# A change to a kernel

A Trainium2 kernel in raw Bass. Each change is traced through the code before it is run; then its result is given, and at the end why.

## The inputs

From the reference program:

~~~python
D_MODEL = 1024
BATCH = 1
SEQ = 128
DEPTH = 1
DEC_BATCH = 1
DEC_SEQ = 512
PAST_LEN = 128
F32 = jnp.float32
GRID_W = 64
D_MIX = 512
A_HEADS = 8
A_HD = 64
A_LORA_W = 64
A_LORA_A = 64
A_LORA_G = 128
B_HEADS = 8
B_HD = 64
WIN_R = 8
WIN_C = 16
C_GROUP = 16
C_GROUPS = D_MIX // C_GROUP
C_STATE = 64
N_EXPERTS = 64
TOP_K = 8
N_GROUPS = 8
TOPK_GROUPS = 4
D_EXPERT = 128
D_SHARED = 128
ROUTED_SCALE = 2.5
LN_EPS = 1e-5
GN_EPS = 64e-5
NEG = -1e30
Q_BLOCK = 128
DN_ALPHA = (2 * DEPTH) ** 0.25
DN_BETA = (8 * DEPTH) ** -0.25
A_COLS = 3 * D_MIX + 2 * A_LORA_W + 2 * A_LORA_A + A_LORA_G
IN_COLS = A_COLS + 3 * D_MIX + D_MIX + 3 * D_MODEL
kernel_name = 'hybrid_rwkv7_natten_s5_moe_diffusion_step'
~~~

The reference program's inputs, by name, type and shape:

~~~text
x_prompt: float32 [1, 128, 1024]
x_sample: float32 [1, 512, 1024]
c: float32 [1, 1024]
cache_na_k: float32 [1, 1, 8, 128, 64]
cache_na_v: float32 [1, 1, 8, 128, 64]
state_rwkv: float32 [1, 1, 2, 8, 64, 64]
state_s5_re: float32 [1, 1, 2, 32, 64]
state_s5_im: float32 [1, 1, 2, 32, 64]
c_ctx: float32 [1024]
w_ada: float32 [1, 1024, 6144]
b_ada: float32 [1, 6144]
w_in: float32 [1, 1024, 7040]
rwkv_mu: float32 [1, 1920]
rwkv_w0: float32 [1, 2, 512]
rwkv_w2: float32 [1, 2, 64, 512]
rwkv_a0: float32 [1, 2, 512]
rwkv_a2: float32 [1, 2, 64, 512]
rwkv_g2: float32 [1, 128, 512]
rwkv_kk: float32 [1, 512]
rwkv_ka: float32 [1, 512]
rwkv_rk: float32 [1, 512]
rwkv_gn_g: float32 [1, 512]
rwkv_gn_b: float32 [1, 512]
na_rpb: float32 [1, 8, 15, 31]
s5_a_re: float32 [1, 2, 32, 64]
s5_a_im: float32 [1, 2, 32, 64]
s5_log_dt: float32 [1, 2, 32]
s5_b_re: float32 [1, 32, 64, 16]
s5_b_im: float32 [1, 32, 64, 16]
s5_c_re: float32 [1, 32, 16, 64]
s5_c_im: float32 [1, 32, 16, 64]
s5_d: float32 [1, 512]
s5_w_glu: float32 [1, 512, 512]
s5_b_glu: float32 [1, 512]
w_branch: float32 [1, 3, 512, 1024]
w_out: float32 [1, 1024, 1024]
ln1_g: float32 [1, 1024]
ln1_b: float32 [1, 1024]
router_w: float32 [1, 1024, 64]
router_bias: float32 [1, 64]
exp_w_gate: float32 [1, 64, 1024, 128]
exp_w_up: float32 [1, 64, 1024, 128]
exp_w_down: float32 [1, 64, 128, 1024]
sh_w_gate: float32 [1, 1024, 128]
sh_w_up: float32 [1, 1024, 128]
sh_w_down: float32 [1, 128, 1024]
ln2_g: float32 [1, 1024]
ln2_b: float32 [1, 1024]
~~~

## The kernel

This version passes the check below. Parts that the changes do not touch are left out, as marked.

~~~python
# ... lines 1 to 3 stand in the diff
from concourse.alu_op_type import AluOpType as ALU
F32 = mybir.dt.float32
F32R = mybir.dt.float32r
I32 = mybir.dt.int32
U32 = mybir.dt.uint32
ACT = mybir.ActivationFunctionType
AX = mybir.AxisListType
ds = bass.ds
P = 128
D = 1024
KT = D // P
TS, TP = 512, 128
N = TS + TP
NT = N // P
MIX = 512
MT = MIX // P
HEADS, HD = 8, 64
ACOLS = 3 * MIX + 2 * 64 + 2 * 64 + 128
RT = ACOLS // P
QCOL, KCOL, VCOL, UCOL, GCOL = ACOLS, ACOLS + MIX, ACOLS + 2 * MIX, ACOLS + 3 * MIX, ACOLS + 4 * MIX
GRID_W, WIN_C, WIN_R = 64, 16, 8
# ... lines 25 to 29 left out
E_N, E_F, TOPK = 64, 128, 8
# ... lines 31 to 33 left out
ZW = 644
# ... lines 35 to 40 left out
class Chain:
    def __init__(self, eng, sem, base=0):
        self.eng, self.sem, self.base, self.n = eng, sem, base, 0
    def __call__(self, ins):
        self.n += 1
        ins.then_inc(self.sem, 1)
        self.eng.wait_ge(self.sem, self.base + self.n)
class Mem:
    pass
def sems(nc, m, names):
    new = [nc.alloc_semaphore(name) for name in names.split()]
    m.phase_sems += new
    return new
# ... lines 54 to 62 left out
G_N, G_CH, G_ST = 32, 16, 64
GP = G_N // 2
CH = 8
NCS, NCP = TS // CH, TP // CH
# ... lines 67 to 69 left out
R_T, K_T, V_T, LW_T, LA_T, LG_T = 0, MT, 2 * MT, 3 * MT, 3 * MT + 1, 3 * MT + 2
LEVELS = 7
U_R, U_KK, U_SIG, U_KD, U_BD = 0, 1, 2, 4, 6
ZA = [K_T, K_T + 1, K_T + 2, K_T + 3, LW_T, LA_T, LG_T, V_T, V_T + 1, V_T + 2, V_T + 3, R_T, R_T + 1, R_T + 2, R_T + 3]
ZCOLS = ([t * P for t in ZA] + [KCOL + q * P for q in range(MT)] + [QCOL + q * P for q in range(MT)]
         + [UCOL + q * P for q in range(MT)])
# ... lines 76 to 81 stand in the diff
KP_TAU = {RT + 1 + q: q for q in range(MT)}
VT_TAU = {21 + t: t for t in range(NT)}
ST_TAU = 17
# ... lines 85 to 101 left out
def front_phase(nc, m, a):
    with ExitStack() as ctx:
        def sb(name, shape, dt=F32):
            return ctx.enter_context(nc.sbuf_tensor(name, shape, dt))
        def pb(name, shape):
            return ctx.enter_context(nc.psum_tensor(name, shape, F32))
        zr = sb("zr", [P, RT, ZW])
        w_ada = zr[:].rearrange("p t c -> p (t c)")[:, 0:2 * KT * 512].rearrange("p (b k n) -> p b k n", b=2, k=KT)
        hT = m.hT
        w_in = sb("w_in_sb", [P, 4, KT, P])
        ad = sb("w_ad_sb", [P, 2, KT, P])
# ... lines 113 to 118 left out
        ps_s, ps_p = pb("ps_s", [P, 2, 512]), pb("ps_p", [P, 2, 512])
        ps_ad = pb("ps_ad", [P, 512])
        px = [pb(f"ps_x{i}", [P, 512]) for i in range(3)]
        s5c = ctx.enter_context(ExitStack())
        def s5b(name, shape):
            return s5c.enter_context(nc.sbuf_tensor(name, shape, F32))
# ... lines 125 to 133 left out
        crow = s5b("s5_crow", [P, 2, 2, P])
        dt_row, dt = s5b("s5_dt_row", [P, 2, GP, 2]), s5b("s5_dt", [P, 2, GP])
# ... lines 136 to 141 stand in the diff
        kk = sb("rw_kk", [P, MT, N])
        sq, rn = sb("rw_sq", [P, 2, N]), sb("rw_rn", [P, 2, N])
        w2, a2 = sb("rw_w2", [P, MIX]), sb("rw_a2", [P, MIX])
        s_in = sb("rw_sin", [HD, 2, HEADS, HD])
        sg, bds = sb("rw_sg", [P, 4, N]), sb("rw_bd", [P, 2, N])
# ... lines 147 to 150 left out
        cm, cmT = sb("ad_cm", [P, 64]), sb("ad_cmT", [64, P])
        pc, a8 = m.pc, m.a8
# ... lines 153 to 162 stand in the diff
            nc, m, "s_p5 s_p5c s_d5 s_p5b s_p5_mm s_c5_mm s_pc s_csb s_dt s_sin s_exps s_dve5 s_pl5 s_bb s_msk0 s_msk s_vt "
            "s_at s_at_mm s_at_sb s_at_o0 s_at_o1 s_t_mm s_tm s_t_sb s_vt_out s_tt_out")
        (m.r_w, m.r_st, m.r_pool, m.r_blk, m.r_lev, m.r_st_mm, m.r_sm, m.r_act, m.r_kk, m.r_sq, m.r_n_mm, m.r_rt, m.r_dve,
         m.r_kkn, m.r_lora, m.r_mm, m.r_sg, m.r_bd, m.r_kd, m.r_v_mm, m.r_v_sb, m.r_v_o0, m.r_v_o1, m.r_o0, m.r_o1, m.r_o2,
         m.r_o3, m.r_bo0, m.r_bo1, m.r_spill, m.r_km) = sems(
            nc, m, "r_w r_st r_pool r_blk r_lev r_st_mm r_sm r_act r_kk r_sq r_n_mm r_rt r_dve r_kkn r_lora r_mm r_sg r_bd r_kd "
            "r_v_mm r_v_sb r_v_o0 r_v_o1 r_o0 r_o1 r_o2 r_o3 r_bo0 r_bo1 r_spill r_km")
        land_b, land_w, land_a = [m.s_b0, m.s_b1], [m.s_w0, m.s_w1, m.s_w2, m.s_w3], [m.s_a0, m.s_a1]
        z_out, v_out, at_out = [m.s_z_out0, m.s_z_out1], [m.s_v_out0, m.s_v_out1], [m.s_at_o0, m.s_at_o1]
        vt_out, sg_out, bd_out = [m.r_v_o0, m.r_v_o1], [m.r_o0, m.r_o1, m.r_o2, m.r_o3], [m.r_bo0, m.r_bo1]
        w_ada_t = a["w_ada"].rearrange("(k p) n -> p k n", p=P)
        def z_parts(tau):
            if tau < RT:
                return zr[:, ZA[tau], ZS:ZS + TS], zr[:, ZA[tau], ZP:ZP + TP]
            return zst[:, tau % 2, 0:TS], zst[:, tau % 2, TS:N]
# ... lines 178 to 183 stand in the diff
            for n in range(2):
                eng.wait_ge(at_out[n], 16 * 8)
        def last_z_out(tau):
            return 16 * ((tau - RT) // 2 + 1)
        def out_lora(sp, n):
            kind, f, d = lora(n)
            if kind == 0:
                sp.wait_ge(m.r_sg, n + 1)
                sp.dma_start(m.u_dram[U_SIG + d, :, f], sg[:, n % 4]).then_inc(sg_out[n % 4], 16)
            else:
                sp.wait_ge(m.r_bd, n - 7)
                sp.dma_start(m.u_dram[U_BD + d, :, f], bds[:, n % 2]).then_inc(bd_out[n % 2], 16)
                sp.wait_ge(m.r_kd, n - 7)
                sp.dma_start(m.u_dram[U_KD + d, :, f], sg[:, n % 4]).then_inc(sg_out[n % 4], 16)
        with nc.Block() as block:
            @block.sync
            def _(sp):
                def tile_in(i):
                    if i < NZ:
                        col = ZCOLS[i]
                    else:
                        col = VCOL + (i % 4) * P
                    sp.dma_start(w_in[:, i % 4], a["w_in_t"][:, :, col:col + P]).then_inc(land_w[i % 4], 16)
                def ada_in(j):
                    c0 = (2 * KT + j) * P
                    sp.dma_start(ad[:, j % 2], w_ada_t[:, :, c0:c0 + P]).then_inc(land_a[j % 2], 16)
# ... lines 210 to 216 left out
                for i in range(2, 4):
                    tile_in(i)
# ... lines 219 to 224 stand in the diff
                        sp.wait_ge(m.s_z_act, tau)
                        sp.wait_ge(m.s_z_dve, tau)
# ... lines 227 to 248 left out
                    if tau == 18:
                        sp.wait_ge(m.s_sh, RT)
                        sp.dma_start(m.u_dram[U_R], zr[:, R_T:R_T + MT, 0:N]).then_inc(m.r_spill, 16)
                    if tau == 22:
                        sp.wait_ge(m.r_kkn, MT)
# ... lines 254 to 278 stand in the diff
                             vst[:, (NT - 1) % 2].rearrange("p (h d) -> p h d", h=HEADS)).then_inc(m.s_nv_out, 16)
                sp.wait_ge(m.s_kp, 1)
                sp.dma_start(a["new_k"].rearrange("h t d -> t h d"), kp_sb[:].rearrange("p (h d) -> p h d", h=HEADS)).then_inc(m.s_kp_out, 16)
                sp.wait_ge(m.s_cmT, 1)
                sp.dma_start(m.mods_dram.rearrange("c (j i) -> j c i", i=P)[2 * KT:6 * KT], cmT[:]).then_inc(m.s_cm_out, 16)
                sp.wait_ge(z_out[0], 16 * (NZ - RT) // 2)
                sp.wait_ge(z_out[1], 16 * (NZ - RT) // 2)
# ... lines 286 to 294 left out
                sp.wait_ge(m.s_nv_out, 16)
                sp.wait_ge(m.s_kp_out, 16)
                sp.wait_ge(m.s_cm_out, 16)
            @block.gpsimd
            def _(pool):
                G = nc.gpsimd
                link = Chain(pool, m.r_pool)
# ... lines 302 to 313 left out
                for c, name in enumerate(("s5_c_re", "s5_c_im")):
                    for j in range(GP):
                        pool.dma_start(crow[(j % 8) * G_CH:(j % 8 + 1) * G_CH, c, j // 8, :].rearrange("h (e p) -> h e p", e=2),
# ... lines 317 to 326 left out
                G.memset(m.imask[:], 1.0)
                G.memset(m.neghalf[:], -0.5)
                link(G.memset(blk[:], 1.0))
                for buf, base in ((m.smask, -1), (m.imask, 0)):
# ... lines 331 to 336 left out
                G.affine_select(out=blk[:, HD:P], in_=blk[:, HD:P], compare_op=ALU.is_ge, fill=0.0, base=-HD,
                                pattern=[[0, HD]], channel_multiplier=1).then_inc(m.r_blk, 1)
                clink = Chain(pool, m.s_pl5)
# ... lines 340 to 345 left out
                for tau in range(1, RT + 1):
# ... lines 347 to 351 left out
                    G.tensor_tensor(nb[:, (tau - 1) % 2], zr[:, t, 0:ZW - 2], zr[:, t, 2:ZW], ALU.add).then_inc(m.s_nb, 1)
# ... lines 353 to 364 left out
            def _(pe):
                mm, turn = nc.tensor.matmul, nc.tensor.transpose
                def z_tile(tau):
# ... lines 368 to 373 left out
                        pe.wait_ge(m.s_ht, KT)
                    for k in range(KT):
                        if tau == 0:
                            pe.wait_ge(m.s_ht, k + 1)
                        mm(ps_s[:, b, :], w_in[:, r, k, :], hT[:, k, 0:TS], start=(k == 0), stop=(k == KT - 1))
# ... lines 379 to 390 stand in the diff
                    else:
                        pe.wait_ge(m.s_csb, 1)
                    pe.wait_ge(m.s_at, d + 1)
                    for j in range(4):
                        last = turn(px[2][:, j * P:(j + 1) * P], atd[:, c, 4 * j4 + j].rearrange("p t h -> p (t h)"), m.ident[:])
                    last.then_inc(m.s_at_mm, 1)
                def local(i, d, j4):
# ... lines 398 to 400 left out
                    for j in range(4):
                        jj = 4 * j4 + j
                        for c in range(2):
                            for e in range(2):
                                pr = slice(e * G_ST, (e + 1) * G_ST)
                                last = mm(px[e][:, j * P:(j + 1) * P], atd[pr, c, jj].rearrange("p t h -> p (t h)"),
                                          vtd[pr, c, jj].rearrange("p t h -> p (t h)"), start=(c == 0), stop=(c == 1))
                                if j == 3 and c == 1:
                                    last.then_inc(m.s_t_mm if e else m.s_tm, 1)
                def norm(f):
                    pe.wait_ge(m.r_sq, f + 1)
                    if f == 0:
                        pe.wait_ge(m.r_blk, 1)
                        pe.wait_ge(m.r_sm, 1)
                    else:
                        pe.wait_ge(m.r_rt, f)
                    mm(px[0][:], blk[:], sq[:, f % 2, 0:TS], start=True, stop=True)
                    mm(px[1][:, 0:TP], blk[:], sq[:, f % 2, TS:N], start=True, stop=True).then_inc(m.r_n_mm, 1)
                def lora_mm(n):
                    kind, f, d = lora(n)
                    wt, tile = (w2, LW_T) if kind == 0 else (a2, LA_T)
                    pr = slice(d * HD, (d + 1) * HD)
                    if n == 0:
# ... lines 424 to 433 stand in the diff
                pe.wait_ge(m.s_silu, 1)
                for i in range(16):
# ... lines 436 to 438 left out
                    for k in range(KT):
                        last = mm(ps_ad[:, 2 * i:2 * i + 2], w_ada[:, j % 2, k, c * P:(c + 1) * P], m.c_silu[:, k, :],
                                  start=(k == 0), stop=(k == KT - 1))
                    last.then_inc(m.s_ada, 1)
                    if i == 7:
                        pe.wait_ge(m.s_p5, 64)
                        turn(px[1][:, 0:P], rows[:], m.ident[:]).then_inc(m.s_p5_mm, 1)
# ... lines 446 to 448 left out
                for k in range(KT):
                    if k >= 2:
                        pe.wait_ge(m.s_ht, k - 1)
                    for t in range(NT - 1):
                        turn(px[k % 2][:, t * P:(t + 1) * P], x_sb[:, t, k * P:(k + 1) * P], m.ident[:])
                    o = px[2][:, 0:P] if k % 2 == 0 else ps_p[:, 1, 0:P]
                    turn(o, x_sb[:, NT - 1, k * P:(k + 1) * P], m.ident[:]).then_inc(m.s_xt_mm, 1)
                for tau in range(NZ):
                    z_tile(tau)
                    if tau == 0:
                        pe.wait_ge(m.s_p5c, 16 * 32)
                        for q in range(4):
                            last = turn(px[2][:, q * P:(q + 1) * P], crow[:, q // 2, q % 2, :], m.ident[:])
# ... lines 462 to 467 left out
                    if tau == ST_TAU:
                        pe.wait_ge(m.r_st, 16)
                        pe.wait_ge(m.s_t_sb, 16)
                        for d in range(2):
                            for q in range(MT):
                                last = turn(px[0][:, (d * MT + q) * HD:(d * MT + q + 1) * HD],
                                            s_in[:, d, 2 * q:2 * q + 2].rearrange("v h k -> v (h k)"), m.ident[0:HD, 0:HD])
                        last.then_inc(m.r_st_mm, 1)
# ... lines 476 to 482 stand in the diff
                        q = KP_TAU[tau]
                        if q == 0:
                            pe.wait_ge(m.s_at_sb, 16)
                        turn(px[2][:, q * P:(q + 1) * P], zst[:, (tau - 1) % 2, TS:N], m.ident[:]).then_inc(m.s_kp_mm, 1)
                    if tau in VT_TAU:
                        t = VT_TAU[tau]
                        pe.wait_ge(m.s_kp, 1)
                        if t:
                            pe.wait_ge(m.r_v_sb, t)
                        for q in range(MT):
                            last = turn(px[2][:, q * P:(q + 1) * P], zr[:, V_T + q, t * P:(t + 1) * P], m.ident[:])
                        last.then_inc(m.r_v_mm, 1)
                for i in range(NZ, NZ + NV):
                    pe.wait_ge(land_w[i % 4], 16 * (i // 4 + 1))
                for t in range(NT):
                    if t < 2:
                        pe.wait_ge(m.s_z_act, NZ)
                    else:
                        pe.wait_ge(m.s_v_sb, t - 1)
                    for k in range(KT):
# ... lines 503 to 509 stand in the diff
            @block.scalar
            def _(act):
                A = nc.scalar.activation
                for name, (c0, n) in PCOLS.items():
# ... lines 514 to 520 left out
                A(m.c_silu[:], m.pcol[:, 0:2 * KT].rearrange("p (c k) -> p k c", c=2), ACT.Silu).then_inc(m.s_silu, 1)
# ... lines 522 to 531 left out
                for k in range(KT):
                    act.wait_ge(m.s_xt_mm, k + 1)
                    A(hT[:, k, 0:TS], px[k % 2][:], ACT.Identity, scale=m.modT[:, 1, k, 0:1], bias=m.modT[:, 0, k, 0:1])
                    o = px[2][:, 0:P] if k % 2 == 0 else ps_p[:, 1, 0:P]
                    A(hT[:, k, TS:N], o, ACT.Identity, scale=m.modT[:, 1, k, 1:2], bias=m.modT[:, 0, k, 1:2]).then_inc(m.s_ht, 1)
# ... lines 537 to 545 left out
                def at_evict(n):
# ... lines 547 to 551 left out
                    A(at_st[:, n % 2], px[2][:], ACT.Identity).then_inc(m.s_at_sb, 1)
# ... lines 553 to 557 left out
                def rooted(f):
# ... lines 559 to 561 left out
                    A(rn[:, f % 2, 0:TS], px[0][:], ACT.Sqrt)
                    A(rn[:, f % 2, TS:N], px[1][:, 0:TP], ACT.Sqrt).then_inc(m.r_rt, 1)
                def lora_sg(n):
                    kind, f, d = lora(n)
                    b0 = PCOLS["rwkv_w0"][0] if kind == 0 else PCOLS["rwkv_a0"][0]
                    b = m.pcol[:, b0 + d * MT + f:b0 + d * MT + f + 1]
# ... lines 568 to 575 stand in the diff
                        act.wait_ge(m.s_z_act, tau)
                        act.wait_ge(m.s_z_dve, tau)
                        act.wait_ge(m.s_mu, 1)
                        if tau >= 3:
                            act.wait_ge(m.s_sh, tau - 2)
                        t = ZA[tau - 1]
                        A(zs[:, (tau - 1) % 2], zr[:, t, 1:ZW - 1], ACT.Identity, scale=mu2[:, 0, t:t + 1]).then_inc(m.s_zs, 1)
# ... lines 583 to 586 left out
                    if tau == ST_TAU:
                        act.wait_ge(m.s_sh, RT)
                        overlay_free(act)
                        A(zr[:, LW_T, 0:N], zr[:, LW_T, 0:N], ACT.Tanh).then_inc(m.r_lora, 1)
                        A(lgs[:], zr[:, LG_T, 0:N], ACT.Sigmoid).then_inc(m.r_lora, 1)
                        for f in range(2):
                            squared(f)
                    for f in NORM_TAU.get(tau, ()):
                        rooted(f)
                        if f + 2 < MT:
                            squared(f + 2)
                    for n in LORA_TAU.get(tau, ()):
                        lora_sg(n)
                    if tau in KP_TAU and KP_TAU[tau] == MT - 1:
                        act.wait_ge(m.s_kp_mm, MT)
                        A(kp_sb[:], px[2][:], ACT.Identity).then_inc(m.s_kp, 1)
                    if tau in VT_TAU:
                        t = VT_TAU[tau]
                        act.wait_ge(m.r_v_mm, t + 1)
                        if t >= 2:
                            act.wait_ge(vt_out[t % 2], 16 * (t // 2))
                        A(vts[:, t % 2], px[2][:], ACT.Identity).then_inc(m.r_v_sb, 1)
                for t in range(NT):
                    act.wait_ge(m.s_v_mm, t + 1)
                    if t >= 2:
                        act.wait_ge(v_out[t % 2], 16 * (t // 2))
                    A(vst[:, t % 2], ps_s[:, t % 2, :], ACT.Identity).then_inc(m.s_v_sb, 1)
            @block.vector
            def _(dve):
                V = nc.vector
                link = Chain(dve, m.s_dve5)
# ... lines 618 to 620 left out
                V.tensor_copy(m.pcol[:], px[0][:, 0:NPCOL]).then_inc(m.s_pcol, 1)
# ... lines 622 to 631 left out
                V.tensor_copy(pc[:], px[1][:, 0:P].rearrange("p (n d j) -> p n d j", n=4, d=2)).then_inc(m.s_pc, 1)
# ... lines 633 to 644 left out
                pm = ps_ad[:, 0:32].rearrange("p (v k c) -> p v k c", v=2, c=2)
# ... lines 646 to 648 left out
                for c0, c1 in ((0, ZS), (ZS + TS, ZP), (ZP + TP, ZW)):
                    last = V.memset(zr[:, 0:RT, c0:c1], 0.0)
# ... lines 651 to 697 left out
                dve.wait_ge(m.r_blk, 1)
                llink = Chain(dve, m.r_lev)
# ... lines 700 to 705 left out
                def z_evict(tau):
# ... lines 707 to 711 left out
                    V.tensor_copy(z_parts(tau)[1], ps_p[:, tau % 2, 0:TP]).then_inc(m.s_z_dve, 1)
                def shift(i):
# ... lines 714 to 716 left out
                    V.scalar_tensor_tensor(zr[:, t, 0:TS], nb[:, i % 2, 0:TS], mu2[:, 1, t:t + 1], zs[:, i % 2, 0:TS],
                                           ALU.mult, ALU.add)
                    V.scalar_tensor_tensor(zr[:, t, TS:N], nb[:, i % 2, ZP - 1:ZP - 1 + TP], mu2[:, 1, t:t + 1],
                                           zs[:, i % 2, ZP - 1:ZP - 1 + TP], ALU.mult, ALU.add).then_inc(m.s_sh, 1)
                def masked(d, j4):
# ... lines 722 to 728 left out
                    for e in range(2):
                        o = tt[:, 8 * j4 + e:8 * j4 + 8:2, :]
                        x = px[e][:].rearrange("p (j q) -> p j q", j=4)
# ... lines 732 to 742 left out
                def keys(n):
                    kind, f, d = lora(n)
                    if kind == 0:
                        return
                    dve.wait_ge(m.r_sg, n + 1)
                    dve.wait_ge(m.r_kkn, MT)
                    if n >= 10:
                        dve.wait_ge(bd_out[n % 2], 16 * ((n - 8) // 2))
                    V.tensor_tensor(bds[:, n % 2], kk[:, f], sg[:, n % 4], ALU.mult).then_inc(m.r_bd, 1)
                    dve.wait_ge(m.r_bd, n - 7)
                    V.tensor_scalar(sg[:, n % 4], sg[:, n % 4], m.pcol[:, ka0 + f:ka0 + f + 1], ka1[:, f:f + 1],
# ... lines 754 to 761 stand in the diff
                    if tau < LEVELS:
                        level(tau)
                    if tau in AT_TAU:
                        masked(*AT_TAU[tau])
                    if 1 <= tau <= 4:
                        if tau == 1:
                            dve.wait_ge(m.s_c5_mm, 1)
                            V.tensor_copy(c_sb[:], px[2][:].rearrange("p (c j h) -> p c j h", c=2, h=G_CH)).then_inc(m.s_csb, 1)
# ... lines 770 to 779 left out
                    if tau == ST_TAU:
                        dve.wait_ge(m.s_at_mm, 16)
                        for f in range(MT):
                            if f == 0:
                                overlay_free(dve)
                            V.tensor_scalar(kk[:, f], zr[:, K_T + f, 0:N], m.pcol[:, kk0 + f:kk0 + f + 1], None,
                                            ALU.mult).then_inc(m.r_kk, 1)
                        dve.wait_ge(m.r_st_mm, 1)
# ... lines 788 to 797 stand in the diff
                dve.wait_ge(m.s_cm_mm, 1)
                V.tensor_copy(cmT[:], px[0][0:64, 0:P]).then_inc(m.s_cmT, 1)
        nc.all_engine_barrier()
def s5_scan(nc, m, a):
    NSL = 2 * NC
    with ExitStack() as ctx:
        def sb(name, shape):
            return ctx.enter_context(nc.sbuf_tensor(name, shape, F32))
# ... lines 806 to 810 left out
        (m.s_lu, m.s_la, m.s_lt, m.s_u_mm, m.s_u_sb, m.s_zz_mm, m.s_zz_sb, m.s_x5, m.s_y5_mm, m.s_y5_sb, m.s_f5_mm, m.s_f5_sb,
         m.s_ge5, m.s_glu_mm, m.s_glu_sb, m.s_glu_w, m.s_out5, m.s_fin_mm, m.s_fin_sb, m.s_du5, m.s_sp5, m.s_yc5, m.s_ut_mm,
         m.s_ut_sb, m.s_wt_sb) = sems(
            nc, m, "s_lu s_la s_lt s_u_mm s_u_sb s_zz_mm s_zz_sb s_x5 s_y5_mm s_y5_sb s_f5_mm s_f5_sb s_ge5 s_glu_mm s_glu_sb "
            "s_glu_w s_out5 s_fin_mm s_fin_sb s_du5 s_sp5 s_yc5 s_ut_mm s_ut_sb s_wt_sb")
        def pb(name, shape):
            return ctx.enter_context(nc.psum_tensor(name, shape, F32))
# ... lines 818 to 828 left out
        (m.g5_mm, m.g5_sg, m.g5_o0, m.g5_o1) = sems(nc, m, "g5_mm g5_sg g5_o0 g5_o1")
        g5_out = [m.g5_o0, m.g5_o1]
        ps_gate = [ps_g, ps_u[:].rearrange("p b q c -> p b (q c)")]
        with nc.Block() as block:
# ... lines 833 to 853 left out
            def _(pe):
# ... lines 855 to 882 left out
                for t in range(GT_S5):
# ... lines 884 to 887 left out
                    for k in range(KT):
                        w = m.g_w[:, t % GATE_RING, k, :]
                        nc.tensor.matmul(o[:, 0, :], w, m.hT[:, k, 0:TS], start=(k == 0), stop=(k == KT - 1))
                        last = nc.tensor.matmul(o[:, 1, 0:TP], w, m.hT[:, k, TS:N], start=(k == 0), stop=(k == KT - 1))
                    last.then_inc(m.g5_mm, 1)
            @block.scalar
            def _(act):
# ... lines 895 to 907 left out
                for t in range(GT_S5):
# ... lines 909 to 912 left out
                    nc.scalar.activation(gs[:, t % 2, 0:TS], o[:, 0, :], ACT.Sigmoid)
                    nc.scalar.activation(gs[:, t % 2, TS:N], o[:, 1, 0:TP], ACT.Sigmoid).then_inc(m.g5_sg, 1)
# ... lines 915 to 946 left out
        with nc.Block() as block:
# ... lines 948 to 960 left out
            def _(pe):
                nc.tensor.transpose(ps_g[0:G_ST, 0, 0:P], fin[:].rearrange("p c d j -> p (c d j)"), m.ident[:]).then_inc(m.s_fin_mm, 1)
                pe.wait_ge(m.s_lt, 80)
                def outputs(j4):
# ... lines 965 to 971 left out
                    for j in range(4):
                        for d in range(2):
                            for c in range(2):
                                for e in range(2):
                                    pr = slice(e * G_ST, (e + 1) * G_ST)
                                    last = nc.tensor.matmul(ps_z[0:NC, 2 * (j4 % 2) + e, j, :], x[pr, c, 4 * j4 + j, d * NC:(d + 1) * NC],
# ... lines 978 to 1032 left out
            def _(act):
# ... lines 1034 to 1047 left out
                for f in range(MT):
                    act.wait_ge(m.s_glu_mm, f + 1)
                    nc.scalar.activation(yc[:, f, 0:TS], ps_g[:, 0, :], ACT.Sigmoid, bias=m.pcol[:, b0 + f:b0 + f + 1])
                    nc.scalar.activation(yc[:, f, TS:N], ps_g[:, 1, 0:TP], ACT.Sigmoid,
                                         bias=m.pcol[:, b0 + f:b0 + f + 1]).then_inc(m.s_glu_sb, 1)
# ... lines 1053 to 1060 left out
def rwkv_phase(nc, m, a):
    with ExitStack() as ctx:
        def sb(name, shape):
            return ctx.enter_context(nc.sbuf_tensor(name, shape, F32))
# ... lines 1065 to 1077 left out
def gate_lane(nc, m, a, ctx):
    hT, w, land, WR = m.hT, m.g_w, m.g_land, GATE_RING
    gs = ctx.enter_context(nc.sbuf_tensor("gt_s", [P, 2, N], F32))
    ps_s = ctx.enter_context(nc.psum_tensor("ps_gs", [P, 512], F32))
    ps_p = ctx.enter_context(nc.psum_tensor("ps_gp", [P, 512], F32))
    m.b_mm, m.b_sg, m.b_o0, m.b_o1 = sems(nc, m, "b_mm b_sg b_o0 b_o1")
# ... lines 1084 to 1115 left out
    def act_lane(act):
        for t in range(GT_S5, GT):
# ... lines 1118 to 1123 left out
            nc.scalar.activation(gs[:, t % 2, TS:N], ps_p[:, 0:TP], ACT.Sigmoid).then_inc(m.b_sg, 1)
            yield
    return sp_lane, pe_lane, act_lane
NSLOT = NDR + 1
def attention_lane(nc, m, a, ctx):
# ... lines 1129 to 1131 left out
    def sb(name, shape):
        return ctx.enter_context(nc.sbuf_tensor(name, shape, F32))
# ... lines 1134 to 1138 left out
    bias = sb("at_bias", [P, 2, NSLOT, GRID_W])
# ... lines 1140 to 1144 left out
    ps_x, ps_y = (ctx.enter_context(nc.psum_tensor(x, [P, 512], F32)) for x in ("ps_ax", "ps_ay"))
    rpb_dram = nc.dram_tensor("rpb_dram", [HEADS * NDR, 127], F32)
    (m.n_ck, m.n_cv, m.n_rpb, m.n_rp0, m.n_rp, m.n_rpw, m.n_rev, m.n_lo, m.n_msk, m.n_tlo, m.n_thi, m.n_in0, m.n_in1,
     m.n_ck_mm, m.n_ckT, m.n_sc, m.n_lk, m.n_st, m.n_ex, m.n_tr, m.n_pA, m.n_pD, m.n_pv, m.n_o, m.n_rc, m.n_yt, m.n_yz,
     m.n_w0, m.n_w1) = sems(
# ... lines 1150 to 1163 left out
    def sp_lane(sp):
# ... lines 1165 to 1168 left out
        for h in heads():
            for o in range(HSLOTS):
# ... lines 1171 to 1173 left out
                if h + 1 < HEADS:
# ... lines 1175 to 1180 left out
                    if o == 10:
                        sp.wait_ge(m.n_tlo, h + 2)
                        b = (h + 1) % 2
                        sp.dma_start(bias[GRID_W:P, b, 1:NSLOT, :], bias[0:GRID_W, b, 0:NDR, :]).then_inc(m.n_thi, 16)
# ... lines 1185 to 1264 left out
    def dve_lane(dve):
        V = nc.vector
        for h in heads():
            for o in range(HSLOTS):
# ... lines 1269 to 1271 left out
                if h + 1 < HEADS and o == 8:
                    dve.wait_ge(m.n_msk, h + 2)
                    V.tensor_copy(bias[0:GRID_W, (h + 1) % 2, 0:NDR, :], rev[:, :, ::-1]).then_inc(m.n_tlo, 1)
# ... lines 1275 to 1308 left out
    def act_lane(act):
        A = nc.scalar.activation
# ... lines 1311 to 1317 left out
        for h in range(HEADS):
            for i in range(NT):
# ... lines 1320 to 1325 left out
                A(p_sb[:, sl], s_sb[:, sl], ACT.Exp, bias=nmax[:], accum_out=rsum[:]).then_inc(m.n_ex, 1)
# ... lines 1327 to 1336 left out
def rwkv_units(nc, m, a):
# ... lines 1338 to 1340 left out
    with ExitStack() as ctx:
        def sb(name, shape):
            return ctx.enter_context(nc.sbuf_tensor(name, shape, F32))
# ... lines 1344 to 1360 left out
        bank = [banks[:, i] for i in range(4)]
        u_ps = bank[0].rearrange("p q c -> p (q c)").rearrange("p (e q v) -> p e q v", e=2, q=MT)
        s_ps = bank[1]
        (m.c_vt, m.c_in, m.c_one, m.c_cs, m.c_d, m.c_ex, m.c_stage, m.c_gr, m.c_L, m.c_gd, m.c_y1, m.c_xd, m.c_x1, m.c_lj, m.c_g,
         m.c_gsb, m.c_yg, m.c_xg, m.c_yup, m.c_xup, m.c_kb_mm, m.c_kb, m.c_bo_mm, m.c_bo, m.c_stz, m.c_sts, m.c_rh_mm,
         m.c_rh, m.c_u_mm, m.c_un, m.c_y_mm, m.c_y, m.c_s_mm, m.c_s, m.c_st, m.c_sum, m.c_mu, m.c_yc, m.c_sq, m.c_sqs,
         m.c_var, m.c_pow, m.c_nrm, m.c_gn) = sems(
# ... lines 1368 to 1383 left out
        with nc.Block() as block:
# ... lines 1385 to 1406 left out
            def _(pe):
                mm = nc.tensor.matmul
# ... lines 1409 to 1761 left out
def rwkv_finish(nc, m, a):
    with ExitStack() as ctx:
        def sb(name, shape):
            return ctx.enter_context(nc.sbuf_tensor(name, shape, F32))
# ... lines 1766 to 1773 left out
        ps_s = ctx.enter_context(nc.psum_tensor("ps_fs", [P, 2, 512], F32))
        (m.f_w, m.f_gn, m.f_g_mm, m.f_bv, m.f_y, m.f_t_mm, m.f_t, m.f_s_mm, m.f_s, m.f_out, m.f_dve, m.f_ya) = sems(
# ... lines 1776 to 1839 left out
def merge_phase(nc, m, a):
# ... lines 1841 to 1845 left out
    with ExitStack() as c2:
        def sb2(name, shape, dt=F32):
            return c2.enter_context(nc.sbuf_tensor(name, shape, dt))
        y_hi, y_lo = sb2("mg_yh", [P, 2, MT, N], F32R), sb2("mg_yl", [P, 2, MT, N], F32R)
        w_hi, w_lo = sb2("mg_wh", [P, 2, MT, P], F32R), sb2("mg_wl", [P, 2, MT, P], F32R)
        pr = sb2("mg_pr", [P, 2, N])
# ... lines 1852 to 1856 left out
        (m.g_y0, m.g_y1, m.g_y2, m.g_w0, m.g_w1, m.g_w2, m.g_w3, m.g_s0, m.g_s1, m.g_s2, m.g_s3, m.g_yhi, m.g_ylo, m.g_whi,
         m.g_wlo, m.g_b_mm, m.g_pr, m.g_sum, m.o_w, m.o_x, m.o_g) = sems(
# ... lines 1859 to 1864 left out
        with nc.Block() as block:
# ... lines 1866 to 1931 left out
            def _(dve):
# ... lines 1933 to 1937 left out
                for t, (n, f) in enumerate(ORDER):
# ... lines 1939 to 1946 left out
                    if t >= FT:
                        dve.wait_ge(m.g_pr, t + 1)
                        V.tensor_tensor(mT[:, f], mT[:, f], pr[:, b], ALU.add).then_inc(m.g_sum, 1)
                    if t % FT == FT - 2 and t // FT < 2:
                        branch(t // FT + 1)
def residual_phase(nc, m, a):
    FT = D // P
    mT = m.mT
    with ExitStack() as c2:
        def sb3(name, shape):
            return c2.enter_context(nc.sbuf_tensor(name, shape, F32))
# ... lines 1958 to 1964 left out
        (m.o_h2, m.o_hw0, m.o_hw1, m.o_mm, m.o_dve, m.o_sq, m.o_nrm, m.o_ln, m.o_t_mm,
         m.o_ht, m.o_tp, m.o_pl, m.o_sqv) = sems(
# ... lines 1967 to 2055 left out
def router_phase(nc, m, a):
    GE = E_N // EGROUPS
    with ExitStack() as ctx:
        def sb(name, shape, dt=F32):
            return ctx.enter_context(nc.sbuf_tensor(name, shape, dt))
# ... lines 2061 to 2070 left out
        before, ones = sb("ro_before", [P, P]), sb("ro_ones", [P, P])
        col_i, tok_i = sb("ro_coli", [P, P], I32), sb("ro_toki", [P, NT * TOPK + 1], I32)
        col, tok = sb("ro_col", [P, P]), sb("ro_tok", [P, NT * TOPK + 1])
# ... lines 2074 to 2080 left out
        sg, hu, hh = sb("sh_sg", [P, N]), sb("sh_hu", [P, N]), sb("sh_hh", [P, N])
# ... lines 2082 to 2086 left out
        (m.t_w, m.t_b, m.t_mm, m.t_sc, m.t_const, m.t_iota, m.t_dve, m.t_ch, m.t_cnt, m.t_hot, m.t_tid, m.t_je,
         m.t_row, m.u_w, m.u_wd, m.u_g, m.u_sg, m.u_u, m.u_hu, m.u_hh, m.u_dn, m.u_acc) = sems(
            nc, m, "t_w t_b t_mm t_sc t_const t_iota t_dve t_ch t_cnt t_hot t_tid t_je t_row u_w u_wd u_g u_sg u_u u_hu u_hh "
            "u_dn u_acc")
        with nc.Block() as block:
# ... lines 2092 to 2099 left out
            def _(pool):
# ... lines 2101 to 2117 left out
                G.tensor_tensor(hh[:], sg[:], hu[:], ALU.mult).then_inc(m.u_hh, 1)
            @block.tensor
            def _(pe):
                mm = nc.tensor.matmul
# ... lines 2122 to 2136 left out
                for t in range(NT):
                    for h in range(2):
# ... lines 2139 to 2141 left out
                        mm(pd[:, h, :], hh[:, t * P:(t + 1) * P], wd[:, ts512(h)], start=True, stop=True).then_inc(m.u_dn, 1)
# ... lines 2143 to 2157 left out
            def _(act):
                A = nc.scalar.activation
                act.wait_ge(m.t_mm, 1)
                A(sc[:], ps[:], ACT.Sigmoid).then_inc(m.t_sc, 1)
                act.wait_ge(m.u_g, 1)
                A(sg[:, 0:TS], pg[:, 0, :], ACT.Silu)
                A(sg[:, TS:N], pg[:, 1, 0:TP], ACT.Silu).then_inc(m.u_sg, 1)
                act.wait_ge(m.u_u, 1)
                A(hu[:, 0:TS], pg[:, 0, :], ACT.Identity)
                A(hu[:, TS:N], pg[:, 1, 0:TP], ACT.Identity).then_inc(m.u_hu, 1)
# ... lines 2168 to 2253 left out
def moe_phase(nc, m, a):
    with ExitStack() as ctx:
        def sb(name, shape, dt=F32):
            return ctx.enter_context(nc.sbuf_tensor(name, shape, dt))
# ... lines 2258 to 2262 left out
        sg, hh = sb("me_sg", [P, P]), sb("me_hh", [P, P])
        yb = sb("me_yb", [P, 2, D])
        scr = sb("me_scr", [P, 3])
        ps_x = ctx.enter_context(nc.psum_tensor("ps_jx", [P, 2, D], F32))
        ps_g, ps_u = (ctx.enter_context(nc.psum_tensor(x, [P, 512], F32)) for x in ("ps_jg", "ps_ju"))
        ps_d = ctx.enter_context(nc.psum_tensor("ps_jd", [P, D], F32))
        w_land, d_land, x_land = (sems(nc, m, " ".join(f"{x}{s}" for s in range(JG))) for x in ("j_w", "j_d", "j_x"))
        (m.j_ids, m.j_outs, m.j_scr, m.j_turn, m.j_xt, m.j_up, m.j_sg, m.j_hh, m.j_dn, m.j_y, m.j_yw0, m.j_yw1) = sems(
# ... lines 2271 to 2282 left out
        with nc.Block() as block:
# ... lines 2284 to 2332 left out
            def _(pe):
                mm = nc.tensor.matmul
# ... lines 2335 to 2368 left out
            def _(act):
# ... lines 2370 to 2373 left out
                def silu(n):
                    act.wait_ge(m.j_up, n + 1)
                    wait(act, m.j_hh, n)
                    nc.scalar.activation(sg[:], ps_g[:, 0:P], ACT.Silu).then_inc(m.j_sg, 1)
# ... lines 2378 to 2405 left out
def combine_phase(nc, m, a):
    with ExitStack() as ctx:
        def sb(name, shape, dt=F32):
            return ctx.enter_context(nc.sbuf_tensor(name, shape, dt))
# ... lines 2410 to 2468 left out
def build(nc, a):
# ... lines 2470 to 2484 left out
    with ExitStack() as ctx:
        m.phase_sems = []
        def sb(stack, name, shape):
            return stack.enter_context(nc.sbuf_tensor(name, shape, F32))
# ... lines 2489 to 2491 left out
        m.c_silu = sb(ctx, "c_silu", [P, KT, 2])
# ... lines 2493 to 2561 left out
~~~

## The check

Each version is built for the chip and then run in the instruction-level simulator with its race detector on. The run must end, and the outputs must be finite and agree with the reference within bounds. A version can fail by a data race, a semaphore race, a deadlock, NaN or inf, wrong values, a read of memory that it has not written, or a refusal by the build. The simulator fills memory that was never written with NaN and refuses most reads of bytes that still belong to an earlier tile.

## Change 1, to the kernel above

~~~diff
--- before.py
+++ after.py
@@ -1,3 +1,4 @@
+import itertools
 from contextlib import ExitStack
 import concourse.bass as bass
 from concourse import mybir
@@ -76,6 +77,9 @@
 ZSLOT = [MT + q for q in range(MT)] + [q for q in range(MT)] + [2 * MT + q for q in range(MT)]
 NZ, NV = len(ZCOLS), MT
 ADA_LATE = 4 * KT
+LATE_TAU = {5: 1, 6: 2, 7: 2, 8: 2, 13: 2, 14: 2, 15: 2, 16: 2, 18: 2, 19: 1, 20: 1, 21: 2, 22: 2, 23: 2, 24: 1, 25: 1, 26: 1,
+            27: 1, 28: 1, 29: 1, 30: 1}
+LATE_TAU = dict(zip(LATE_TAU, (range(e - n, e) for n, e in zip(LATE_TAU.values(), itertools.accumulate(LATE_TAU.values())))))
 AT_TAU = {5: (0, 0), 6: (0, 1), 7: (0, 2), 8: (0, 3), 13: (1, 0), 14: (1, 1), 15: (1, 2), 16: (1, 3)}
 NORM_TAU = {18: (0, 1), 19: (2, 3)}
 LORA_TAU = {20: (0, 1, 2), 21: (3, 4, 5), 22: (6, 7), 23: (8, 9), 24: (10, 11), 25: (12, 13), 26: (14, 15)}
@@ -136,6 +140,7 @@
         w = s5b("s5_w", [P, 16, 2, GP])
         pw = s5b("s5_pw", [P, 2, CH, 2, 2, GP])
         b_sb, bb = s5b("s5_b", [P, 2, GP, G_CH]), s5b("s5_bb", [P, 2, 2, GP, G_CH])
+        part = crow
         c_sb = s5b("s5_c", [P, 2, GP, G_CH])
         msk, tm2 = s5b("s5_msk", [P, 2, CH, G_CH]), s5b("s5_tm2", [P, 4, P])
         s5c.close()
@@ -153,10 +158,10 @@
         (m.s_c, m.s_x, m.s_b0, m.s_b1, m.s_w0, m.s_w1, m.s_w2, m.s_w3, m.s_a0, m.s_a1, m.s_ident, m.s_pcol_mm, m.s_pcol,
          m.s_silu, m.s_ada, m.s_mod, m.s_xt_mm, m.s_ht, m.s_z_mm, m.s_z_act, m.s_z_dve, m.s_ad_mm, m.s_z_out0,
          m.s_z_out1, m.s_pad, m.s_mu, m.s_nb, m.s_zs, m.s_sh, m.s_kp_mm, m.s_kp, m.s_kp_out, m.s_v_mm, m.s_v_sb, m.s_v_out0,
-         m.s_v_out1, m.s_nv_out, m.s_cm, m.s_cm_mm, m.s_cmT, m.s_cm_out) = sems(
+         m.s_v_out1, m.s_nv_out, m.s_cm, m.s_cm_mm, m.s_cmT, m.s_cm_out, m.s_late, m.s_part) = sems(
             nc, m, "s_c s_x s_b0 s_b1 s_w0 s_w1 s_w2 s_w3 s_a0 s_a1 s_ident s_pcol_mm s_pcol s_silu s_ada s_mod s_xt_mm s_ht "
             "s_z_mm s_z_act s_z_dve s_ad_mm s_z_out0 s_z_out1 s_pad s_mu s_nb s_zs s_sh s_kp_mm s_kp s_kp_out s_v_mm "
-            "s_v_sb s_v_out0 s_v_out1 s_nv_out s_cm s_cm_mm s_cmT s_cm_out")
+            "s_v_sb s_v_out0 s_v_out1 s_nv_out s_cm s_cm_mm s_cmT s_cm_out s_late s_part")
         (m.s_p5, m.s_p5c, m.s_d5, m.s_p5b, m.s_p5_mm, m.s_c5_mm, m.s_pc, m.s_csb, m.s_dt, m.s_sin, m.s_exps, m.s_dve5,
          m.s_pl5, m.s_bb, m.s_msk0, m.s_msk, m.s_vt, m.s_at, m.s_at_mm, m.s_at_sb, m.s_at_o0, m.s_at_o1, m.s_t_mm, m.s_tm,
          m.s_t_sb, m.s_vt_out, m.s_tt_out) = sems(
@@ -178,6 +183,8 @@
         def lora(n):
             kind, f, d = n // 8, n // 2 % MT, n % 2
             return kind, f, d
+        def lora_p(n):
+            return ps_p[:, n % 2, 2 * TP:3 * TP]
         def overlay_free(eng):
             eng.wait_ge(m.s_tt_out, 16)
             eng.wait_ge(m.s_vt_out, 64)
@@ -219,6 +226,8 @@
                 for j in range(2):
                     ada_in(j)
                 for tau in range(NZ):
+                    for n in LORA_TAU.get(tau - 1, ()):
+                        out_lora(sp, n)
                     sp.wait_ge(m.s_z_mm, tau + 1)
                     tile_in(tau + 4)
                     if tau > RT:
@@ -254,25 +263,24 @@
                         sp.dma_start(m.u_dram[U_KK], kk[:]).then_inc(m.r_spill, 16)
                         sp.wait_ge(m.r_lora, 2)
                         sp.dma_start(m.lg_dram, lgs[:]).then_inc(m.r_spill, 16)
-                    if tau - 1 in LORA_TAU:
-                        for n in LORA_TAU[tau - 1]:
-                            out_lora(sp, n)
                     if tau - 1 in VT_TAU:
                         t = VT_TAU[tau - 1]
                         sp.wait_ge(m.r_v_sb, t + 1)
                         sp.dma_start(m.vtok_dram[t], vts[:, t % 2]).then_inc(vt_out[t % 2], 16)
-                    sp.wait_ge(m.s_ad_mm, tau + 1)
-                    ada_in(tau + 2)
+                    for j in LATE_TAU.get(tau, ()):
+                        sp.wait_ge(m.s_late, j + 1)
+                        ada_in(j + 2)
                 tau = NZ
                 sp.wait_ge(m.s_z_act, tau)
                 sp.wait_ge(m.s_z_dve, tau)
                 sp.dma_start(m.z_dram[ZSLOT[tau - 1 - RT]], zst[:, (tau - 1) % 2]).then_inc(z_out[(tau - 1) % 2], 16)
-                for j in range(NZ + 2, ADA_LATE):
-                    sp.wait_ge(m.s_ad_mm, j - 1)
-                    ada_in(j)
                 for n in LORA_TAU[NZ - 1]:
                     out_lora(sp, n)
                 for t in range(NT):
+                    for j in LATE_TAU.get(NZ + t, ()):
+                        if j + 2 < ADA_LATE:
+                            sp.wait_ge(m.s_late, j + 1)
+                            ada_in(j + 2)
                     sp.wait_ge(m.s_v_sb, t + 1)
                     sp.dma_start(m.zv_dram[t], vst[:, t % 2]).then_inc(v_out[t % 2], 16)
                 sp.dma_start(a["new_v"].rearrange("h t d -> t h d"),
@@ -379,12 +387,15 @@
                     for k in range(KT):
                         last = mm(ps_p[:, b, 0:TP], w_in[:, r, k, :], hT[:, k, TS:N], start=(k == 0), stop=(k == KT - 1))
                     last.then_inc(m.s_z_mm, 1)
-                def ada_late(j):
-                    pe.wait_ge(land_a[j % 2], 16 * (j // 2 + 1))
-                    for k in range(KT):
-                        last = mm(ps_ad[:, 2 * (16 + j):2 * (16 + j) + 2], ad[:, j % 2, k, :], m.c_silu[:, k, :],
-                                  start=(k == 0), stop=(k == KT - 1))
-                    last.then_inc(m.s_ad_mm, 1)
+                def ada_late(tau):
+                    for j in LATE_TAU.get(tau, ()):
+                        if j == 0:
+                            pe.wait_ge(m.r_blk, 1)
+                        pe.wait_ge(m.s_late, j + 1)
+                        for c in range(2):
+                            col = 2 * (16 + j) + c
+                            last = mm(ps_ad[:, col:col + 1], part[:, j % 2, c, :], m.imask[:, 0, 0:1], start=True, stop=True)
+                        last.then_inc(m.s_ad_mm, 1)
                 def at_turn(n, d, c, j4):
                     if n >= 1:
                         pe.wait_ge(m.s_at_sb, n)
@@ -424,10 +435,10 @@
                         pe.wait_ge(m.r_w, 32)
                         pe.wait_ge(m.r_lora, 1)
                         pe.wait_ge(m.r_rt, MT)
-                    else:
-                        pe.wait_ge(m.r_sg, n)
-                    mm(px[0][:], wt[pr, f * P:(f + 1) * P], zr[pr, tile, 0:TS], start=True, stop=True)
-                    mm(px[1][:, 0:TP], wt[pr, f * P:(f + 1) * P], zr[pr, tile, TS:N], start=True, stop=True).then_inc(m.r_mm, 1)
+                    elif n >= 2:
+                        pe.wait_ge(m.r_sg, n - 1)
+                    mm(px[n % 2][:], wt[pr, f * P:(f + 1) * P], zr[pr, tile, 0:TS], start=True, stop=True)
+                    mm(lora_p(n), wt[pr, f * P:(f + 1) * P], zr[pr, tile, TS:N], start=True, stop=True).then_inc(m.r_mm, 1)
                 pe.wait_ge(m.s_ident, 2)
                 pe.wait_ge(m.s_c, 16 * len(PCOLS))
                 turn(px[0][:, 0:NPCOL], prow, m.ident[0:NPCOL, 0:NPCOL]).then_inc(m.s_pcol_mm, 1)
@@ -476,7 +487,7 @@
                     items = [(norm, f) for f in NORM_TAU.get(tau, ())] + [(lora_mm, n) for n in LORA_TAU.get(tau, ())]
                     for item, x in items[:1]:
                         item(x)
-                    ada_late(tau)
+                    ada_late(tau - 1)
                     for item, x in items[1:]:
                         item(x)
                     if tau in KP_TAU:
@@ -503,7 +514,7 @@
                         last = mm(ps_s[:, t % 2, :].rearrange("p (r c) -> p r c", r=4), hT[:, k, t * P:(t + 1) * P], w_in[:, :, k, :],
                                   start=(k == 0), stop=(k == KT - 1))
                     last.then_inc(m.s_v_mm, 1)
-                    ada_late(NZ + t)
+                    ada_late(NZ + t - 1)
                 pe.wait_ge(m.s_cm, 1)
                 pe.wait_ge(m.r_sg, 16)
                 turn(px[0][0:64, 0:P], cm[:], m.ident[:]).then_inc(m.s_cm_mm, 1)
@@ -568,8 +579,8 @@
                     act.wait_ge(m.r_mm, n + 1)
                     if n >= 4:
                         act.wait_ge(sg_out[n % 4], 16 * (n // 4))
-                    A(sg[:, n % 4, 0:TS], px[0][:], ACT.Sigmoid, bias=b)
-                    A(sg[:, n % 4, TS:N], px[1][:, 0:TP], ACT.Sigmoid, bias=b).then_inc(m.r_sg, 1)
+                    A(sg[:, n % 4, 0:TS], px[n % 2][:], ACT.Sigmoid, bias=b)
+                    A(sg[:, n % 4, TS:N], lora_p(n), ACT.Sigmoid, bias=b).then_inc(m.r_sg, 1)
                 for tau in range(NZ):
                     z_evict(tau)
                     if 1 <= tau <= RT:
@@ -754,8 +765,26 @@
                                     ALU.mult, ALU.add).then_inc(m.r_km, 1)
                     dve.wait_ge(m.r_km, n - 7)
                     V.tensor_tensor(sg[:, n % 4], sg[:, n % 4], zr[:, K_T + f, 0:N], ALU.mult).then_inc(m.r_kd, 1)
+                plink = Chain(dve, m.s_part)
+                def sum_rows(tau):
+                    for j in LATE_TAU.get(tau, ()):
+                        dve.wait_ge(land_a[j % 2], 16 * (j // 2 + 1))
+                        if j >= 2:
+                            dve.wait_ge(m.s_ad_mm, j - 1)
+                        for k in range(KT):
+                            for c in range(2):
+                                o, x, r = part[:, j % 2, c, :], ad[:, j % 2, k, :], m.c_silu[:, k, c:c + 1]
+                                if k == 0:
+                                    last = V.tensor_scalar(o, x, r, None, ALU.mult)
+                                else:
+                                    last = V.scalar_tensor_tensor(o, x, r, o, ALU.mult, ALU.add)
+                            if k < KT - 1:
+                                plink(last)
+                        last.then_inc(m.s_late, 1)
                 klink = Chain(dve, m.r_dve)
                 for tau in range(NZ):
+                    for n in LORA_TAU.get(tau - 1, ()):
+                        keys(n)
                     z_evict(tau)
                     if 2 <= tau < RT + 2:
                         shift(tau - 2)
@@ -788,10 +817,11 @@
                         V.tensor_copy(m.st[:], px[0][:].rearrange("p (d q v) -> p d q v", d=2, q=MT)).then_inc(m.r_sm, 1)
                     for f in NORM_TAU.get(tau, ()):
                         unit_k(f)
-                    for n in LORA_TAU.get(tau - 1, ()):
-                        keys(n)
+                    sum_rows(tau)
                 for n in LORA_TAU[NZ - 1]:
                     keys(n)
+                for t in range(NT):
+                    sum_rows(NZ + t)
                 dve.wait_ge(m.s_ad_mm, ADA_LATE)
                 V.tensor_tensor(cm[:].rearrange("p (j c) -> p j c", c=2), ps_ad[:, 32:96].rearrange("p (j c) -> p j c", c=2),
                                 m.pcol[:, b0 + 16:b0 + 48].unsqueeze(2).to_broadcast([P, ADA_LATE, 2]), ALU.add).then_inc(m.s_cm, 1)
~~~

### Trace

1. Hunks in diff order.
 - Import `itertools`; the `LATE_TAU` schedule.
 - `part = crow`, [P,2,2,P], 2048 bytes per partition.
 - Semaphores `s_late` and `s_part`.
 - `lora_p(n)`: columns 256:384 of `ps_p` bank n%2.
 - SP: `out_lora` moves to the head of the trip; `ada_in(j+2)` is now gated by `s_late`.
 - PE: `ada_late` multiplies `part` by `m.imask[:, 0, 0:1]`, one trip later; `lora_mm` alternates `px[n % 2]`, with its tail in `lora_p(n)`.
 - ACT: `lora_sg` reads those places.
 - DVE: `sum_rows` added; `keys` moved before `z_evict`.

2. Schedule. The counts 1,2,2,2 | 2,2,2,2 | 2,1,1 | 2,2,2 | 1×7 sum to 32 = `ADA_LATE`. Ranges: 5→{0}, 6→{1,2}, 16→{13,14}, 18→{15,16}, 21→{19,20}, 26→{27}, 30→{31}. NZ = 15+12 = 27 and NT = 5. PE calls `ada_late` with -1..25, then 26..30. DVE calls `sum_rows` with 0..26, then 27..31. Every j appears once on each.

3. Is the new sum the same number? DVE forms sum over k of `ad[p,k,:] * c_silu[p,k,c]`, and PE sums over p with a column of ones. The output columns 2*(16+j)+c match the old ones. Each matmul has start=True and one column, so clearing the bank's bits harms no finished data. Column 0 of `imask` must be all ones. It starts from `G.memset(m.imask[:], 1.0)`, but the selects are left out; an inclusive mask keeping p >= i would give ones. The j == 0 wait on `r_blk` is for a later Pool instruction; the chaining in between is left out.

4. DVE hazards in `sum_rows`. At each k, c=0 and then c=1 run, and `plink(last)` waits on c=1 before the next k reads `o`. The DVE is a strict FIFO, so c=0 has another DVE instruction and a wait behind it. At k=7, `last.then_inc(m.s_late, 1)` publishes. The scalars are [P,1] fp32 in SBUF, and all starts are partition 0: legal.

5. Reuse of `part` and `ad`. For j=2, `s_ad_mm >= 1` means matmul 0 is done with slot 0. For j=20, >= 19 means matmul 18 is done; PE issues it in trip 21 through `ada_late(20)`. For j=31, >= 30 covers matmul 29, issued in V trip t=2. `ada_in(j+2)` waits `s_late >= j+1`, so DVE has read that `ad` slot. `ada_in(31)` comes at t=2 (j=29 belongs to tau 28, t=1; it is issued there), before j=31 is needed at t=3.

6. `crow` as storage. PE's transposes of it at tau 0 are awaited by DVE through `dve.wait_ge(m.s_c5_mm, 1)` at tau 1, and the first write is at tau 5. But `crow` sits in `s5c`, closed before `kk`, `sq`, `rn`, `w2`, `a2`, `s_in`, `sg`, `bds` are allocated. Those take 10240+5120+5120+2048+2048+4096+10240+5120 = 44032 bytes. Does one cover `crow` while `part` lives to tau 31? What precedes `crow` is in lines 125 to 133, left out. If the three arrays `atd`, `vtd`, `tt`, at 16384 bytes each, precede it, they give 49152, which clears the 44032. Lines 147 to 150 add unseen buffers on the other side. Not decidable; a risk.

7. Deadlock at the densest trips. SP at tau 24 first waits `r_kd` 1 and 2 from `keys(8)`, `keys(9)`. DVE runs those at the start of tau 24, needing `r_sg` 10 from ACT's trip 23, which needs PE's `lora_mm(9)` of trip 23. PE's trip 23 also needs `s_late` 23 from DVE's trip 22. `lora_sg(12)` at tau 25 waits `sg_out[0]` 48, supplied by output n=8 at SP's tau 24. `keys(10)` waits `bd_out[0]` 16, from the same trip. `sum_rows(23)`, j=24, needs matmul 22, in PE's trip 23 after `lora_mm(8)`, whose `r_sg >= 7` comes from ACT's trip 22. No cycle.

8. `lora_mm` at byte level. n=2 waits `r_sg >= 1`, so `px[0]` and `lora_p(0)` have been read. n=15 waits 14, so n=13 has been read. n=1 has no wait of its own but follows n=0 on PE, which waited `r_rt` MT for the norm reads of `px[1]`. The z tile uses columns 0:128 and `lora_p` 256:384, so the bytes are disjoint.

9. At bank level the question differs, because `ps_p[:, b]` is one whole 2 KiB bank. At tau 20, `z_tile(20)` ends with the increment to `s_z_mm`, and DVE then copies `ps_p[:, 0, 0:TP]`. PE goes on to `lora_mm(0)`, whose waits are `r_w`, `r_lora`, `r_rt`, and writes `lora_p(0)` in bank 0. No wait on `s_z_dve >= 21` stands in front. The DVE read of bank 0 and the PE write of bank 0, all quadrants, are unordered. The 512-column matmul first delays PE but is not an order, and DVE can arrive late behind `sum_rows`.

10. Second site. At tau 20 `lora_sg(1)` reads `lora_p(1)` in bank 1. PE passes `lora_mm(2)` on `r_sg >= 1` and starts `z_tile(21)`, which writes `ps_p[:, 1, 0:TP]`. Its waits are partly left out, but a bank handshake on z evictions covers trip 19, before `lora_sg(1)`. The printed lines show nothing that asks for `r_sg >= 2`. The old code kept this tail in `px[1]`, with `pe.wait_ge(m.r_sg, n)`.

11. Does disjointness of columns excuse it? The Trainium skill's page on PSUM says that a TensorE write and a VectorE or ScalarE access to one bank and quadrant collide even at different columns, and that the guard must be by bank. The older code fits this: odd k of the transposes goes to bank 1 of `ps_p` rather than to spare columns of `px[2]`.

12. Weighing. Arithmetic, slot counts and waits hold. The storage under `part` and the column of `imask` rest on unseen lines. The printed fault is the unordered sharing of `ps_p` banks from tau 20 onward, missing on every schedule as an ordering though its overlap in time may vary. A detector that compares only bytes would let it through, which keeps a pass plausible. The forecast is a PSUM bank conflict, reported as a data race, first between DVE's `z_evict(20)` and `lora_mm(0)`.

Verdict before the run: it fails with a data race (chance of passing: 45 in 100).

### Result

The version failed with a data race.

~~~text
PsumBankConflict: PSUM bank conflict (core 0): DVE READ(ps_p) and the earlier PE WRITE(ps_p) both use PSUM bank 2, partitions 0-31, and nothing orders them: the earlier instruction is PE instruction #758 and engine DVE is only synchronized with PE instructions through #756.
Prior Instruction I-1430 :  PE Matmult out=[dt.float32@ps_p_set+256:[[1024, 128], [1, 128]]] in=[dt.float32@zr_set+8240:[[9660, 64], [1, 128]], dt.float32@rw_w2_set:[[512, 64], [1, 128]]] start_tensor_calc=True stop_tensor_calc=True tile_size=(64, 128) tile_position=(0, 0)  update:S[r_mm]++1
Current Instruction I-2935 : DVE TensorCopy wait:S[s_kp_mm]>=4 out=[dt.float32@z_st_set+512:[[1280, 128], [1, 128]]] in=[dt.float32@ps_p_set:[[1024, 128], [1, 128]]]  update:S[s_z_dve]++1
~~~

## Trying a fix

Steps 9 and 10 found this. PE #758, `I-1430`, is `lora_mm(0)` writing at `ps_p_set+256`; DVE's `I-2935` is `z_evict(20)` reading the same bank 2, ordered only through #756. The repair must order each `lora_p` bank against z evictions before it and the z tile after it.

~~~diff
--- before.py
+++ after.py
@@ -466,4 +466,6 @@
                     turn(o, x_sb[:, NT - 1, k * P:(k + 1) * P], m.ident[:]).then_inc(m.s_xt_mm, 1)
                 for tau in range(NZ):
+                    for n in LORA_TAU.get(tau - 1, ()):
+                        pe.wait_ge(m.r_sg, n + 1)
                     z_tile(tau)
                     if tau == 0:
@@ -486,4 +488,6 @@
                         last.then_inc(m.r_st_mm, 1)
                     items = [(norm, f) for f in NORM_TAU.get(tau, ())] + [(lora_mm, n) for n in LORA_TAU.get(tau, ())]
+                    if tau in LORA_TAU:
+                        pe.wait_ge(m.s_z_dve, tau + 1)
                     for item, x in items[:1]:
                         item(x)
~~~

PE enters the low-rank matmuls only after DVE's `z_evict(tau)`, and the next z tile only after ACT has read every `lora_p`, so PE, ACT and DVE are ordered in both banks. The new waits could close a cycle, but `z_evict` precedes `sum_rows`, and `sg_out` and `bd_out` come from SP's trip heads, fed by earlier outputs. The alternating `px` banks stay. The storage of `part` and column 0 of `imask` rest on unseen lines and remain the main risk. Chance of passing: 77 in 100.

The patched version passed the check.

The run confirms that the two sets of waits satisfy the check; the patched version was not run on a chip. They cure the fault and keep the alternating `px` banks and `lora_p`, but give up the overlap of a z tile with the previous trip's last sigmoids. Some counts are wider than the banks need: `z_tile(21)` needs `r_sg` 2 for bank index 1 and waits for 3. Neither hunk was tested alone.

## Why change 1 failed

Two engines that access one PSUM bank in the same quadrants need an order between them, even when their columns are disjoint. The rule comes from the Trainium skill's page on PSUM. Before the change the low-rank tail stayed in `px[1][:, 0:TP]`, never entered `ps_p`, and was guarded by `pe.wait_ge(m.r_sg, n)`. By that page, overlapping accesses on a chip raise `PSUM_COLLISION`, and the read can return wrong data; whether they overlap there was not run.

The trace in hindsight. Step 9 decided it, and step 11 supplied the bank rule. Step 5 has false words: "`ada_in(31)` comes at t=2". j=29 belongs to tau 28 = NZ+1, so it is issued at t=1, as that step's own parenthesis says. The message does not reach the second site of step 10, which rested partly on left-out waits; the patched version orders it as well, with the wait on `r_sg` before the z tile. Steps 6 and 3 rested on unseen lines or a guess. The patched version keeps `part = crow` and column 0 of `imask` and passed, so in this check neither doubt became a fault, although the printed lines still do not show why.

To carry over. When a matmul output moves into spare columns of a PSUM bank that another engine drains, check that it is ordered with that engine's accesses to the same bank and 32-partition quadrants, and that the next matmul into that bank and those quadrants is ordered after the new output's reader, since disjoint columns do not separate them.
